# A change to a kernel

A Trainium2 kernel in raw Bass. Each change is traced through the code before it is run; then its result is given, and at the end why.

## The inputs

From the reference program:

~~~python
D_MODEL = 1024
BATCH = 1
SEQ = 256
DEPTH = 1
N_MIXERS = 2
RMS_EPS = 1e-6
GN_EPS = 1e-6
NEG_INF = -1e30
NSA_HEADS = 16
NSA_HEAD_DIM = 64
NSA_KV_GROUPS = 4
NSA_Q_PER_GROUP = NSA_HEADS // NSA_KV_GROUPS
NSA_WIDTH = NSA_HEADS * NSA_HEAD_DIM
NSA_KV_WIDTH = NSA_KV_GROUPS * NSA_HEAD_DIM
CMP_BLOCK = 32
CMP_STRIDE = 16
CMP_HIDDEN = 256
SLC_BLOCK = 64
SLC_TOPN = 16
SLC_Q_BLOCK = 32
WIN_SIZE = 512
WIN_Q_BLOCK = 128
FORCED_SCORE = 1e3
NSA_PROJ = NSA_WIDTH + 6 * NSA_KV_WIDTH + 3 * NSA_HEADS + 3 * NSA_WIDTH
REL_BUCKETS = 32
REL_MAX_DIST = 128
RET_HEADS = 4
RET_QK_DIM = 256
RET_V_DIM = 512
RET_QK_WIDTH = RET_HEADS * RET_QK_DIM
RET_WIDTH = RET_HEADS * RET_V_DIM
RET_CHUNK = 128
ROPE_BASE = 10000.0
RET_PROJ = 2 * RET_QK_WIDTH + 2 * RET_WIDTH
DEPTH_2 = 2
D_MIX = D_MODEL
SB_WIDTH = D_MIX // 2
CONV_WIDTH = D_MIX - SB_WIDTH
SB_HEAD_DIM = 64
SB_HEADS = SB_WIDTH // SB_HEAD_DIM
CONV_K = 3
Q_BLOCK = 128
D_FF = 7 * D_MODEL // 2
N_EXPERTS = 8
TOP_K = 2
def setup_inputs(seed=0):
    out = dict(first_inputs(seed))
    for name, value in second_inputs(seed + 1).items():
        if name != "x":
            out[name + "_2"] = value
    return out
def setup_inputs(seed=0):
    import zlib
    import numpy as np
    out = dict(_drawn_inputs(seed))
    spreads = {}
    factors = {'q_norm_g_2': 5.585,
     'k_norm_g_2': 4.736,
     'conv_b_2': 3.216,
     'attn_out_g_2': 2.892,
     'ple_norm_g_2': 81.075,
     'conv_out_g_2': 3.533,
     'ffn_norm_g_2': 4.069}
    for name, (base, spread) in spreads.items():
        noise = np.random.default_rng([zlib.crc32(name.encode()), seed]).standard_normal(out[name].shape)
        drawn = base * np.exp(spread * noise) if base else spread * noise
        out[name] = __import__('jax').numpy.asarray(drawn.astype(out[name].dtype))
    for name, factor in factors.items():
        out[name] = (out[name] * factor).astype(out[name].dtype)
    return out
~~~

## The kernel

This version passes the check below. Parts that the changes do not touch are left out, as marked.

~~~python
from contextlib import ExitStack
import numpy as np
import concourse.bass as bass
from concourse import mybir
F32 = mybir.dt.float32
F32R = mybir.dt.float32r
I32 = mybir.dt.int32
U32 = mybir.dt.uint32
ALU = mybir.AluOpType
ACT = mybir.ActivationFunctionType
AX = mybir.AxisListType.X
P = 128
S = 256
NT = S // P
# ... lines 15 to 17 left out
KU = 4
NH, DH, NG = 16, 64, 4
# ... lines 20 to 28 left out
LREV = 384
SHIFTS = 3
SH = 8
FF = 3584
# ... lines 33 to 38 stand in the diff
AHEAD = SPL - 1
UNITS_ROUND = 2 * NFB * 2 + FF // (KU * P) * 2
BLOCKS_ROUND = 2 * NFB
SMALL_PARTS = (("gains", 7 * KD), ("square", 7 * P), ("tril", 64), ("diag", 8), ("ogain", 2 * KD), ("qkg", 4),
# ... lines 43 to 81 left out
    before = nsa + mix(0) + ffn("dense_w1_2", "dense_w3_2", "dense_w2_2") + ple(0) + mix(1)
    return before, ffn("moe_w1_2", "moe_w3_2", "moe_w2_2"), ple(1)
def first_unit_of():
    at, out = 0, {}
    for name, n in (("kv_c", 2), ("gate", 1), ("q", 4), ("kv_s", 2), ("kv_w_cmp", 6), ("z", 12),
                    ("nsa_out", 4), ("in0", 12), ("o0", 4), ("ffn0", UNITS_ROUND), ("ple0", 6), ("in1", 12),
                    ("o1", 4), ("ffn1", UNITS_ROUND)):
# ... lines 89 to 92 left out
def build(nc, t, out):
    U = first_unit_of()
    B = {}
    nblk = 0
    for name, n in (("kv_c", 1), ("q", 2), ("kv_s", 1), ("kv_w", 1), ("cmp", 1), ("z", 6),
                    ("nsa_out", 2), ("in0", 6), ("o0", 4), ("ffn0", BLOCKS_ROUND), ("ple0", 4),
                    ("in1", 6), ("o1", 4), ("ffn1", BLOCKS_ROUND)):
        B[name] = nblk
# ... lines 101 to 104 left out
    for name, n, units in (("kv_c", 1, 2), ("q", 2, 2), ("kv_s", 1, 2), ("z", 6, 2), ("nsa_out", 2, 2), ("in0", 6, 2), ("o0", 4, 1),
                           ("ffn0", BLOCKS_ROUND, 2), ("in1", 6, 2), ("o1", 4, 1), ("ffn1", BLOCKS_ROUND, 2)):
# ... lines 107 to 118 left out
    before, per_round, after = weight_units()
    assert len(before) == U["ffn1"] and len(per_round) == UNITS_ROUND
    with ExitStack() as ctx:
# ... lines 122 to 140 left out
        ident, ntri, nones, negm, stri, ones, place_ = (part("square")[:, i * P:(i + 1) * P] for i in range(7))
        keep = stri
        tril8, bdiag = part("tril"), part("diag")
        gains = part("gains").rearrange("p (i k) -> p i k", k=KD)
        ogain = part("ogain").rearrange("p (i k) -> p i k", k=KD)
        qkg = part("qkg").rearrange("p (i j) -> p i j", j=2)
        convw = part("convw").rearrange("p (i k j) -> p i k j", i=2, j=4)
# ... lines 148 to 153 stand in the diff
            with ExitStack() as a:
                kc2 = sb("kc2", [P, NT, 2 * NG, 2, DH], scope=a)
                xw = sb("xw", [P, CB, CW], scope=a)
            bias = sb("bias", [P, NH, S], scope=nsa)
# ... lines 158 to 196 left out
        with ExitStack() as mx:
# ... lines 198 to 203 left out
            mixT = sb("mixT", [P, 8, S], scope=mx)
            mixs = sb("mixs", [P, 8, S], scope=mx)
            factor_diag, factor_cols, factor_squares = (mixs[:, j, :] for j in range(3))
            spa = sb("spa", [P, 4, 3 * P], scope=mx)
            spb = sb("spb", [P, 4, 3 * P], scope=mx)
            wT = sb("wT", [P, 4, 3 * P], scope=mx)
# ... lines 210 to 212 left out
            stick_const = sb("stick_const", [P, 4, P], F32R, scope=mx)
# ... lines 214 to 255 left out
        ps = ctx.enter_context(nc.psum_tensor("ps", [P, 8, NB], F32))
# ... lines 257 to 260 left out
        def sem(name, each_round=0):
            per[name] = each_round
            return ctx.enter_context(nc.semaphore(name))
# ... lines 264 to 305 left out
        eps_set = sem("eps_set")
# ... lines 307 to 311 left out
        z_used = sem("z_used")
        y_turned = sem("y_turned")
        qk_squares = sem("qk_squares")
# ... lines 315 to 320 stand in the diff
        conv_high = sem("conv_high")
        conv_low = sem("conv_low")
        pv_copied = sem("pv_copied")
# ... lines 324 to 358 left out
        ln_done = sem("ln_done")
# ... lines 360 to 395 left out
        stick_exp = sem("stick_exp")
        qkT_done = sem("qkT_done")
        mix_squares = sem("mix_squares")
# ... lines 399 to 425 left out
        def turned_place(k, j):
            bank = 4 + j // 2
            return ps[:, bank, (j % 2) * S:(j % 2 + 1) * S]
        def pv_place(j):
            return ps[:, 4 + 2 * j:6 + 2 * j, 3 * P:4 * P]
# ... lines 431 to 440 left out
        def factor(T):
            return st[:, 8 + T:9 + T]
        def unit_columns(v, post):
            if (v >= U["ffn1"]) != post:
                return KU * NB if v >= U["o1"] else before[v][2] * before[v][4]
# ... lines 446 to 515 left out
                sp.dma_start(out[0][T * P:(T + 1) * P, NB:D], h[:, T, NB:D]).then_inc(stored, 16)
            sp.wait_ge(stored, 48)
        @block_.gpsimd
        def _(pool):
# ... lines 520 to 525 stand in the diff
            small(oh_loaded, oh[:], t["c_onehot"])
            small(con_loaded, con[:, FIRST:], t["small"][:, FIRST:])
            small(cmp_loaded, cmpw[:], t["c_cmp"])
            pool.wait_ge(rev_ready, 1)
            pool.dma_start(bias_dram, revb[:].unsqueeze(1).broadcast_to([NH, P, LREV])).then_inc(rev_stored, 16)
            pool.wait_ge(rev_stored, 16)
            pool.wait_ge(window_low, 1)
            pool.dma_start(bias[:], bass.AP(tensor=bias_dram.tensor, offset=P - 1,
                                            ap=[[LREV - 1, P], [P * LREV, NH], [1, S]])).then_inc(bias_loaded, 16)
            pool.wait_ge(o_evac, 1)
            small(postg_loaded, postg[:], t["post_norm_gain"][0:1].broadcast_to([P, D]))
            for i in range(2):
                pool.wait_ge(mixl_done, 2 * i + 2)
                small(p_loaded, pt_in[:], t["pt"][i])
                if i == 0:
# ... lines 541 to 543 left out
                    pool.dma_start(tokens_dram.rearrange("a p d -> p a d"),
                                   zeros[:].unsqueeze(1).broadcast_to([P, 2 * NE + 1, D])).then_inc(rows_cleared, 16)
                    for half in range(2):
                        pool.dma_start(y_dram[half][NE:2 * NE + 1].rearrange("a p n -> p a n"),
                                       zeros[:, 0:NB].unsqueeze(1).broadcast_to([P, NE + 1, NB]))\
# ... lines 549 to 576 left out
            pool.tensor_tensor(h[:], h[:], y_low[:], ALU.add).then_inc(low_added, 1)
# ... lines 578 to 582 left out
        def _(act):
            g = Prog()
            def step(ins):
                g.n += 1
                ins.then_inc(act_step, 1)
                act.wait_ge(act_step, g.n)
            AC = nc.scalar.activation
            def split_to(u, then=None):
                while g.split <= u:
# ... lines 592 to 597 left out
                    for half in range(2):
# ... lines 599 to 606 left out
                        AC(whi[:, v % SPL, c], raw[:, v % RAW, c], ACT.Copy).then_inc(high_done, 1)
                    g.split += 1
            def split_half():
# ... lines 610 to 613 left out
                AC(whi[:, v % SPL, c], raw[:, v % RAW, c], ACT.Copy).then_inc(high_done, 1)
                g.split, g.half = v + half, 1 - half
            def root(k):
                unused = sg[:].rearrange("p a r n -> p (a r n)").rearrange("p (t d) -> p t d", t=NT) if k == 0 else tok
                for i in range(NT):
                    ins = AC(unused[:, i, :], h[:, i, :], ACT.Square, accum_out=st[:, i:i + 1])
                step(ins)
                AC(st[:, 2:4], st[:, 0:2], ACT.Sqrt, scale=1.0 / D, bias=epst[:, 0:1])\
                    .then_inc(root_done, 1)
            def turned_high(k, half):
                for q in range(2):
                    act.wait_ge(h_turned, turned(k, half, q))
                    for j in tiles(half, q):
                        ins = AC(xh[:, j, :], turned_place(k, j), ACT.Copy, scale=gains[:, k, j:j + 1])
                    ins.then_inc(xh_done, 1)
            def start_router(u):
                AC(order[:], part("square")[:, 4 * P:6 * P].rearrange("p (a n) -> p a n", a=2), ACT.Copy)\
# ... lines 631 to 633 left out
                AC(p_high_1[:], pt_in[:], ACT.Copy).then_inc(ph_done, 1)
                split_to(u + 1)
                for half in range(2):
                    b = B["o1"] + 2 + half
                    c = slice(half * NB, (half + 1) * NB)
                    for T in range(NT):
# ... lines 640 to 644 left out
                        ins = AC(tok[:, T, c], h[:, T, c], ACT.Square, accum_out=st[:, o:o + 1])
# ... lines 646 to 648 left out
                    for j in tiles(half, 0):
                        ins = AC(router_x[:, j, :], turned_place(5, j), ACT.Copy, scale=gains[:, 5, j:j + 1])
# ... lines 651 to 653 left out
                for T in range(NT):
                    ins = AC(st[:, 2 + T:3 + T], st[:, 34 + T:35 + T], ACT.Sqrt, scale=1.0 / D,
                             bias=st[:, 36 + T:37 + T])
                ins.then_inc(root_done, 1)
                act.wait_ge(factor_done, 6)
                for T in range(NT):
                    ins = AC(tok[:, T, :], h[:, T, :], ACT.Copy, scale=factor(T))
# ... lines 661 to 671 left out
            def evac(b, dst, src=None, func=ACT.Copy):
                act.wait_ge(half_used, g.through(b))
                AC(dst, both(b) if src is None else src, func).then_inc(banks_free[b % 2], 1)
            def evac_scaled(b, k, dst, n=NB, func=ACT.Copy):
                act.wait_ge(half_used, g.through(b))
                act.wait_ge(factor_done, k + 1)
# ... lines 678 to 684 stand in the diff
                act.wait_ge(xt_loaded[half], 16)
                for q in range(2):
                    for j in tiles(half, q):
                        ins = AC(xh[:, j, :], xt[:, j, :], ACT.Copy, scale=gains[:, 0, j:j + 1])
# ... lines 689 to 697 left out
            for T in range(NT):
                for s in range(2):
                    ins = AC(kc2[:, T, :, s, :], ps[:, pair(b) + T, :].rearrange("p (g d) -> p g d", d=DH), ACT.Copy,
                             scale=factor(T))
            ins.then_inc(banks_free[b % 2], 1)
            act.wait_ge(tab_product, 1)
            AC(revb[:], ps[0:NH, 4, 0:LREV], ACT.Copy).then_inc(rev_ready, 1)
            split_to(U["q"] + 2)
            act.wait_ge(gate_turned, 1)
            for T in range(NT):
                ins = AC(gate[:, T], ps[:, 7, T * 3 * NH:(T + 1) * 3 * NH], ACT.Sigmoid, scale=factor(T))
# ... lines 709 to 713 left out
            AC(xwc[:, :, 0:CW], xw[:], ACT.Copy).then_inc(window_high, 1)
            def evac_kv(i):
                b = B["kv_s"] + i
                act.wait_ge(half_used, g.through(b))
                for T in range(NT):
                    for s in range(2):
                        AC(kd[:, i, T, :, s, :], ps[:, pair(b) + T, 0:NG * DH].rearrange("p (g d) -> p g d", d=DH),
                           ACT.Copy, scale=factor(T))
                    ins = AC(vs[:, i, T, :], ps[:, pair(b) + T, NG * DH:NB], ACT.Copy, scale=factor(T))
# ... lines 723 to 726 left out
            AC(flat(qT[:]), flat(ps[:, 4:8, :]), ACT.Copy).then_inc(qT_done, 1)
# ... lines 728 to 730 left out
            AC(st[:, 60:61], epst[:, 0:1], ACT.Silu)
# ... lines 732 to 735 left out
            AC(kT[:].rearrange("p a g n -> p (a g n)"), flat(ps[:, 4:8, :]), ACT.Copy).then_inc(kT_done, 1)
            split_to(U["z"] + 3)
            act.wait_ge(cmp_logits, 1)
            AC(lc[:], lc[:], ACT.Exp, scale=SC).then_inc(cmp_exp, 1)
            def z_silu(n):
# ... lines 741 to 744 left out
                for T in range(NT):
                    ins = AC(zt[:, T, :], ps[:, z_bank(n) + T, :], ACT.Silu, scale=factor(T))
# ... lines 747 to 751 left out
            def att(i):
                if 1 <= i < 16:
# ... lines 754 to 760 left out
                    AC(pT[:, k % 2, :, 0:T + 1, :], src[:, :, 0:T + 1, :], ACT.Copy).then_inc(pT_done, 1)
# ... lines 762 to 766 left out
                for r in range(RG):
                    ins = AC(sg[:, i % 2, r, 0:nk], sg[:, i % 2, r, 0:nk], ACT.Exp, scale=SC,
                             bias=ast_[:, i, 1, r:r + 1], accum_out=ast_[:, i, 2, r:r + 1])
                ins.then_inc(exp_done, 1)
            def y_high(half):
                act.wait_ge(y_turned, half + 1)
                AC(xh[:, half * KU:(half + 1) * KU, :],
                   ps[:, 4 + 2 * half:6 + 2 * half, :].rearrange("p b (k n) -> p (b k) n", n=S), ACT.Copy)\
# ... lines 775 to 788 left out
            for i in range(2):
# ... lines 790 to 792 left out
                if i:
                    AC(st[:, 22:23], epst[:, 0:1], ACT.Sqrt)
# ... lines 795 to 797 left out
                for T in range(NT):
# ... lines 799 to 801 left out
                    ins = AC(zt[:, T, :], ps[:, pair(b) + T, :], ACT.Square, accum_out=st[:, o:o + 1])
# ... lines 803 to 805 left out
            for T in range(NT):
                ins = AC(st[:, 6 + T:7 + T], st[:, 18 + T:19 + T], ACT.Sqrt, scale=1.0 / D, bias=st[:, 4 + T:5 + T])
            ins.then_inc(post_root, 1)
            def copy_part(b, dst, free, n):
# ... lines 810 to 812 left out
                return AC(dst[:].rearrange("p t n -> p (t n)").rearrange("p (k n) -> p k n", n=S),
                          ps[:, wide(b):wide(b) + 4, S:2 * S], ACT.Copy)
            def dense():
                ub, bb = U["ffn0"], B["ffn0"]
                for f in range(NFB):
                    split_to(ub + 4 * f + 1 + AHEAD)
                    if f == 0:
                        act.wait_ge(factor_spread, 2)
                        AC(dense_cols, spread_place, ACT.Copy).then_inc(factor_copied, 1)
# ... lines 822 to 829 left out
                    AC(flat(hTh[:, f * KU:(f + 1) * KU, :]), flat(ht[:]), ACT.Copy).then_inc(hidden_high, 1)
                split_to(ub + UNITS_ROUND - 1)
            def expert(last_extra):
                ub, bb, fb = U["ffn1"], B["ffn1"], NFB
                def turn(f):
                    act.wait_ge(hidden_turned, g.at(hidden_turned, f + 1))
                    AC(mTh[:, f * KU:(f + 1) * KU, :], ps[:, 6 + f % 2, :].rearrange("p (k n) -> p k n", k=KU),
                       ACT.Copy).then_inc(hidden_high, 1)
# ... lines 838 to 850 left out
                def copy_result(half):
                    act.wait_ge(rows_stored[half], g.at(rows_stored[half], 16))
                    act.wait_ge(half_used, g.at(half_used, 2 * (U["ffn1"] + UNITS_ROUND - 1 + half)))
                    AC(yo[:, half * NB:(half + 1) * NB], ps[:, 4 + half, :], ACT.Copy).then_inc(y_copied, 1)
                split_to(ub + UNITS_ROUND - 1 + AHEAD, lambda: copy_result(0))
                copy_result(1)
            def mix(i):
# ... lines 858 to 864 left out
                for j in range(2):
                    split_to(iu + 2 * j + 1 + AHEAD)
                    evac_scaled(ib + j, 3 * i + 1, qk[:, j])
                    if j == 0:
                        act.wait_ge(factor_spread, 2 * i + 1)
                        AC(factor_cols, ps[:, 4, 0:S], ACT.Copy).then_inc(factor_copied, 1)
                    act.wait_ge(qk_squares, 2 * i + j + 1)
                    AC(qk_ss[:, j], qk_ss[:, j], ACT.Sqrt, scale=1.0 / DH, bias=epst[:, 0:1])\
# ... lines 873 to 875 left out
                AC(stick_const[:], part("square")[:, 0:4 * P].rearrange("p (a n) -> p a n", a=4), ACT.Copy)\
# ... lines 877 to 879 left out
                ou = U[f"o{i}"]
                split_to(iu + 10)
                def log_part(hb):
# ... lines 883 to 892 stand in the diff
                    if n:
                        act.wait_ge(pv_done, n)
                    AC(wT[:], ps[:, 4:8, 0:3 * P], ACT.Exp).then_inc(stick_exp, 1)
# ... lines 896 to 911 stand in the diff
                split_to(ou + 2)
                act.wait_ge(pv_copied, i + 1)
# ... lines 914 to 922 stand in the diff
                             scale=ogain[:, i, 2 + j:3 + j])
                ins.then_inc(mixh_done, 1)
                for j in range(2):
                    ins = AC(mixs[:, 2 + j, :].rearrange("p (t n) -> p t n", t=NT), pv_place(j), ACT.Square)
                ins.then_inc(mix_squares, 1)
                act.wait_ge(mix_sums, 2 * i + 2)
                AC(st[:, 26:28], ps[:, 7, 0:NT], ACT.Sqrt, scale=1.0 / NB, bias=epst[:, 0:1]).then_inc(mix_root, 1)
            def ple():
# ... lines 931 to 933 left out
                AC(ptTh[:], pt_in[:], ACT.Copy).then_inc(ph_done, 1)
                split_to(ub + 3)
                evac_scaled(bb, 3, pg[:, 0], func=ACT.Sigmoid)
                split_to(ub + 6)
                turned_high(4, 0)
                evac_scaled(bb + 2, 3, pg[:, 1], func=ACT.Sigmoid)
            def last_ple():
# ... lines 941 to 950 left out
                evac_scaled(bb + 2, 6, pg[:, 0], func=ACT.Sigmoid)
                b = bb + 3
                for T in range(NT):
                    act.wait_ge(gate_row, T + 1)
                    AC(pg[:, 1, T], ps[:, pair(b) + T, :], ACT.Sigmoid, scale=factor(T)).then_inc(gate_row_made, 1)
# ... lines 956 to 963 left out
            for T in range(NT):
                ins = AC(gw[:, T], gw[:, T], ACT.Exp, scale=factor(T))
            ins.then_inc(gate_exp, 1)
            def split_gathered(n):
                for half in range(2):
                    act.wait_ge(gathered, g.at(gathered, 2 * n + half + 1))
                    for j in range(half * KU, (half + 1) * KU):
                        ins = AC(xgh[:, j, :], gathered_place(j), ACT.Copy, scale=gains[:, 5, j:j + 1])
# ... lines 972 to 984 left out
        def _(dve):
            g = Prog()
            def step(ins):
                g.n += 1
                ins.then_inc(dve_step, 1)
                dve.wait_ge(dve_step, g.n)
# ... lines 991 to 1008 left out
            def invert_root(k):
                dve.wait_ge(root_done, k + 1)
                V.reciprocal(st[:, 8:10], st[:, 2:4]).then_inc(factor_done, 1)
# ... lines 1012 to 1047 left out
            V.tensor_tensor(fold, ident[:, 0:NG * NC_], ident[:, CW:CW + NG * NC_], ALU.add).then_inc(fold_set, 1)
# ... lines 1049 to 1117 left out
            def att(i):
                if i < 16:
# ... lines 1120 to 1125 left out
                    for r in range(RG):
                        hh = grp * RG + r
                        bank = 4 + 2 * (i % 2) + r % 2
# ... lines 1129 to 1139 left out
                if i >= 2 and (i - 2) % 2:
# ... lines 1141 to 1151 left out
                    V.tensor_tensor(
                        ob[:, T, half * NB:(half + 1) * NB].rearrange("p (h d) -> p h d", d=DH),
                        ps[:, 2 + (k // 2) % 2, :].rearrange("p (h d) -> p h d", d=DH),
                        gs.unsqueeze(2).broadcast_to([P, 8, DH]), ALU.mult).then_inc(o_evac, 1)
            def z_product(n):
# ... lines 1157 to 1162 left out
                else:
                    step(V.tensor_tensor(ob[:, :, c], zt[:], ob[:, :, c], ALU.mult))
                    V.tensor_tensor(y[:, :, c], y[:, :, c], ob[:, :, c], ALU.add).then_inc(z_used, 1)
# ... lines 1166 to 1188 left out
            for i in range(2):
# ... lines 1190 to 1198 left out
                if i == 0:
                    dve.wait_ge(post_squares, 2)
                    V.tensor_scalar(st[:, 4:6], st[:, 4:6], 1.0 / D, EPS, ALU.mult, ALU.add).then_inc(post_summed, 1)
# ... lines 1202 to 1213 left out
            def dense():
# ... lines 1215 to 1218 left out
                def add_part(b, dst, part, n):
                    dve.wait_ge(part, n)
                    return V.tensor_tensor(dst, ps[:, wide(b):wide(b) + 4, 0:S], dst, ALU.add)
# ... lines 1222 to 1225 left out
                for f in range(NFB):
# ... lines 1227 to 1234 left out
                    else:
                        add_part(b, gate_, gate_part, f).then_inc(banks_free[b % 2], 1)
# ... lines 1237 to 1246 left out
                    add_part(b, hidden, hidden_part, f + 1).then_inc(banks_free[b % 2], 1)
# ... lines 1248 to 1253 left out
                for j in range(2):
                    dve.wait_ge(half_used, 2 * (U["ple0"] - 1 + j))
                    c = slice(j * NB, (j + 1) * NB)
                    for T in range(NT):
                        ins = V.tensor_tensor(h[:, T, c], h[:, T, c], dense_out(T, j), ALU.add)
# ... lines 1259 to 1289 left out
            def mix(i):
# ... lines 1291 to 1302 left out
                for j in range(2):
# ... lines 1304 to 1306 left out
                    V.tensor_reduce(qk_ss[:, j].rearrange("p t h -> p (t h)"),
                                    sq[:].rearrange("p t (h d) -> p (t h) d", d=DH), AX, ALU.add)\
# ... lines 1309 to 1312 left out
                    V.tensor_tensor(v, v, qk_ss[:, j].rearrange("p t h -> p (t h)").unsqueeze(2)
                                    .broadcast_to([P, NT * SH, DH]), ALU.mult).then_inc(qk_normed, 1)
# ... lines 1315 to 1323 left out
                step(V.tensor_tensor(uT[:], uT[:], factor_squares.unsqueeze(1).broadcast_to([P, 4, S]), ALU.mult))
                def softplus(hb):
                    n = 2 * i + hb
# ... lines 1327 to 1339 stand in the diff
                b = ib + 4
                dve.wait_ge(banks_free[(ib + 3) % 2], g.freed(ib + 3))
                dve.wait_ge(half_used, g.through(b))
# ... lines 1343 to 1346 left out
                for j in range(4):
                    ins = V.tensor_scalar(cv[:, j, :], cu[:, j, 0:S], convw[:, i, j, 0:1], convw[:, i, j, 3:4],
                                          ALU.mult, ALU.add)
                step(ins)
                for k in (1, 2):
                    for j in range(4):
                        ins = V.scalar_tensor_tensor(out=cv[:, j, :], in0=cu[:, j, k:k + S],
                                                     scalar=convw[:, i, j, k:k + 1], in1=cv[:, j, :],
                                                     op0=ALU.mult, op1=ALU.add)
                    step(ins)
                step(V.tensor_tensor(cv[:], cv[:], factor_cols.unsqueeze(1).broadcast_to([P, 4, S]), ALU.mult))
# ... lines 1358 to 1360 left out
                V.tensor_tensor(mixT[:, 4:8, :],
                                ps[:, pair(b):pair(b) + 2, :].rearrange("p b (k n) -> p (b k) n", n=S),
                                cv[:], ALU.mult).then_inc(banks_free[b % 2], 1)
                def low_part(j0, j1, src, semaphore):
                    for j in range(j0, j1):
# ... lines 1366 to 1371 left out
                def mixed(j):
                    return mixT[:, j, :].rearrange("p (t n) -> p t n", t=NT)
                def add_part(b):
                    j = (b - B[f"o{i}"]) % 2
                    dve.wait_ge(half_used, g.through(b))
                    for T in range(NT):
                        c = slice(j * NB, (j + 1) * NB)
                        ins = V.scalar_tensor_tensor(out=h[:, T, c], in0=ps[:, pair(b) + T, :],
                                                     scalar=st[:, 28 + T:29 + T], in1=h[:, T, c], op0=ALU.mult,
                                                     op1=ALU.add)
# ... lines 1382 to 1390 stand in the diff
                dve.wait_ge(mix_root, 2 * i + 1)
                step(V.reciprocal(st[:, 28:30], st[:, 26:28]))
                add_part(B[f"o{i}"])
                split_to(ou + 2)
                dve.wait_ge(mixh_first, i + 1)
                low_part(0, 2, mixed, mixl_done)
# ... lines 1397 to 1404 stand in the diff
                dve.wait_ge(banks_free[(B[f"o{i}"] + 1) % 2], g.freed(B[f"o{i}"] + 1))
                step(V.reciprocal(st[:, 28:30], st[:, 26:28]))
                if i == 0:
                    for j in range(2):
                        add_part(B["o0"] + 2 + j)
# ... lines 1410 to 1419 stand in the diff
                    V.tensor_scalar(st[:, 36:38], st[:, 32:34], 1.0 / D, EPS, ALU.mult, ALU.add)\
                        .then_inc(router_mean, 1)
                    add_part(B["o1"] + 3)
                    router_columns(1)
            def ple():
# ... lines 1425 to 1432 left out
                for j in range(2):
# ... lines 1434 to 1442 left out
                    V.tensor_tensor(h[:, :, c], h[:, :, c], pm[:, 0], ALU.add).then_inc(h_half, 1)
# ... lines 1444 to 1447 left out
            def add_last(half):
                c = slice(half * NB, (half + 1) * NB)
                dve.wait_ge(y_fetched[half], 32)
                for T in range(NT):
                    ins = V.scalar_tensor_tensor(out=h[:, T, c], in0=y_last[:, T, c], scalar=gk[:, 1, T:T + 1],
                                                 in1=h[:, T, c], op0=ALU.mult, op1=ALU.add)
                ins.then_inc(h_combined, 1)
            def last_ple():
# ... lines 1456 to 1469 left out
                V.tensor_tensor(h[:, :, 0:NB], h[:, :, 0:NB], pm[:, 0], ALU.add).then_inc(h_half, 1)
                for T in range(NT):
                    dve.wait_ge(gate_row_made, T + 1)
                    step(V.tensor_tensor(pm[:, 1, T], pm[:, 1, T], pg[:, 1, T], ALU.mult))
                    V.tensor_tensor(h[:, T, NB:D], h[:, T, NB:D], pm[:, 1, T], ALU.add).then_inc(h_last, 1)
# ... lines 1475 to 1484 left out
            other = lg[:].unsqueeze(2).broadcast_to([P, NT, NE, NE])
            own = lg[:].unsqueeze(3).broadcast_to([P, NT, NE, NE])
            lower = tril8.rearrange("p (a b) -> p a b", a=NE).unsqueeze(1).broadcast_to([P, NT, NE, NE])
# ... lines 1488 to 1490 left out
            step(V.tensor_tensor(cmpa[:], cmpa[:], cmpb[:], ALU.add))
            step(V.tensor_reduce(rank[:].rearrange("p t e -> p (t e)"),
                                   cmpa[:].rearrange("p t a b -> p (t a) b"), AX, ALU.add))
            V.tensor_scalar(sel[:], rank[:], 2.0, None, ALU.is_lt).then_inc(sel_done, 1)
            chosen = sel[:].bitcast(F32)
            step(V.tensor_reduce(st[:, 12:14], lg[:], AX, ALU.max))
            V.tensor_tensor(gw[:], lg[:], st[:, 12:14].unsqueeze(2).broadcast_to([P, NT, NE]), ALU.subtract)\
# ... lines 1498 to 1500 left out
            step(V.scalar_tensor_tensor(out=slot[:], in0=ps[:, 1, 0:NT * NE].rearrange("p (t e) -> p t e", t=NT),
                                        scalar=1.0, in1=chosen, op0=ALU.add, op1=ALU.mult))
# ... lines 1503 to 1506 left out
            def count_rounds():
# ... lines 1508 to 1511 left out
                step(V.tensor_scalar(cnt[:, NE + 2:NE + 3], cnt[:, NE + 1:NE + 2], float(NE), None, ALU.add))
                V.tensor_copy(nround[:], cnt[0:1, NE + 2:NE + 3]).then_inc(rounds_known, 1)
            def make_rows():
                low, high = rowf[:, 0], rowf[:, 1]
                step(V.tensor_scalar(low, slot[:], float(P + 1), float((NE - 1) * P), ALU.is_ge, ALU.mult))
                step(V.tensor_tensor(low, low, slot[:], ALU.add))
                step(V.scalar_tensor_tensor(out=low, in0=place_[:, 0:NE].unsqueeze(1).broadcast_to([P, NT, NE]),
                                            scalar=float(P), in1=low, op0=ALU.mult, op1=ALU.add))
# ... lines 1520 to 1524 left out
                V.tensor_tensor(low, low, ends[:, 0].unsqueeze(2).broadcast_to([P, NT, NE]), ALU.is_equal)
                step(V.tensor_tensor(high, high, ends[:, 1].unsqueeze(2).broadcast_to([P, NT, NE]), ALU.is_equal))
                V.tensor_scalar(rowi[:, 0], ends[:, 0], float(2 * NE * P), None, ALU.add)
# ... lines 1528 to 1562 left out
        def _(pe):
# ... lines 1564 to 1608 left out
            def block(u, b, hi, lo, kt=KD, n=NB, nt=NT, units=None, norm=None, between=None):
                bank = pair(b)
# ... lines 1611 to 1857 left out
            def unit_T(u, b, v, norm=None):
# ... lines 1859 to 1861 left out
                for half in range(2):
# ... lines 1863 to 1866 left out
                    if norm is not None:
# ... lines 1868 to 1875 left out
                        for k in ks:
                            kk = v * KU + k
                            for c in range(4):
                                o = ps[:, pair(b) + c // 2, (c % 2) * S:(c % 2 + 1) * S]
                                mm(o, wl[:, k, c * P:(c + 1) * P], xh[:, kk, :], start=False, stop=False,
                                   skip_group_check=True)
# ... lines 1882 to 1890 left out
                    for k in ks:
                        kk = v * KU + k
                        for c in range(4):
                            o = ps[:, pair(b) + c // 2, (c % 2) * S:(c % 2 + 1) * S]
                            w_ = wh[:, k, c * P:(c + 1) * P]
                            mm(o, w_, xh[:, kk, :], start=kk == 0 and c % 2 == 0, stop=False, skip_group_check=True)
                            mm(o, w_, xl[:, kk, :], start=False, stop=False, skip_group_check=True)
                    pe.wait_ge(low_done, g.at(low_done, 2 * u + half + 1))
                    for k in ks:
                        kk = v * KU + k
                        for c in range(4):
                            o = ps[:, pair(b) + c // 2, (c % 2) * S:(c % 2 + 1) * S]
                            ins = mm(o, wl[:, k, c * P:(c + 1) * P], xh[:, kk, :], start=False,
                                     stop=kk == KD - 1, skip_group_check=True)
                    ins.then_inc(half_used, 1)
            def wide_unit(u, b, v):
# ... lines 1907 to 1909 left out
                for half in range(2):
                    ks = range(half * KU // 2, (half + 1) * KU // 2)
                    pe.wait_ge(high_done, g.at(high_done, 2 * u + half + 1))
                    for k in ks:
                        kk = v * KU + k
                        for c in range(4):
                            mm(ps[:, wide(b) + c, :], wh[:, k, c * P:(c + 1) * P],
                               xx[:, kk].rearrange("p a n -> p (a n)"), start=kk == 0, stop=False,
                               skip_group_check=True)
                    pe.wait_ge(low_done, g.at(low_done, 2 * u + half + 1))
                    for k in ks:
                        kk = v * KU + k
                        for c in range(4):
                            ins = mm(ps[:, wide(b) + c, 0:S], wl[:, k, c * P:(c + 1) * P], xh[:, kk, :], start=False,
                                     stop=kk == KD - 1, skip_group_check=True)
                    ins.then_inc(half_used, 1)
            def dense():
# ... lines 1927 to 1931 left out
                mm(spread_place, ones, dense_diag, start=True, stop=True).then_inc(factor_spread, 1)
# ... lines 1933 to 1979 left out
            def mix(i):
# ... lines 1981 to 1985 left out
                for j in range(3):
                    block(iu + 2 * j, ib + j, *X, norm=3 * i + 1 if j == 0 else None)
                    if j == 0:
                        pe.wait_ge(factor_diag_done, 2 * i + 1)
                        mm(ps[:, 4, 0:S], ones, factor_diag, start=True, stop=True).then_inc(factor_spread, 1)
# ... lines 1991 to 1994 left out
                        for T in range(NT):
                            ins = turn(ps[:, 4 + 2 * j + a // 2, (a % 2) * S + T * P:(a % 2) * S + (T + 1) * P],
                                       qk[:, j, T, a * P:(a + 1) * P])
# ... lines 1998 to 2004 stand in the diff
                        mm(ps[:, 4 + a, 0:S], qkT[q, 1, hh // 2, 0:P], qkT[q, 0, hh // 2, :], start=True,
                           stop=False, skip_group_check=True)
                        ins = mm(ps[:, 4 + a, S:S + P], qkT[q, 1, hh // 2, P:S], qkT[q, 0, hh // 2, P:S],
# ... lines 2008 to 2040 stand in the diff
                    if 0 in halves:
                        start_block(b)
                    products(U[f"o{i}"] + j, KU, NB, *X, 0 if j < 2 else KU,
                             [ps[:, pair(b) + T, :] for T in range(NT)], True, True, middle, halves)
                unit_T(iu + 6, ib + 3, 0)
                unit_T(iu + 7, ib + 3, 1)
                pe.wait_ge(qkT_done, i + 1)
                scores(0)
                unit_T(iu + 8, ib + 4, 0)
                unit_T(iu + 9, ib + 4, 1)
# ... lines 2051 to 2061 stand in the diff
                pe.wait_ge(conv_sums_copied, i + 1)
                project(1, (0,))
                stick(1)
                project(1, (1,))
# ... lines 2066 to 2075 stand in the diff
                pe.wait_ge(h_ready, 4 + 1)
                block(ub, bb, *X, norm=3)
                pe.wait_ge(h_ready, 4 + 2)
                pe.wait_ge(pl_done, 1)
# ... lines 2080 to 2118 left out
            for half in range(2):
# ... lines 2120 to 2124 left out
                for k in range(half * KU, (half + 1) * KU):
                    for T in range(NT):
                        ins = mm(ps[:, 4, T * NE:(T + 1) * NE], router_x[:, k, T * P:(T + 1) * P], rw[:, k, :],
                                 start=k == 0 and T == 0, stop=k == KD - 1, skip_group_check=True)
            ins.then_inc(router_logits, 1)
            keep_busy(5, U["ffn1"])
            pe.wait_ge(banks_free[(B["o1"] + 2) % 2], g.freed(B["o1"] + 2))
            pe.wait_ge(banks_free[(B["o1"] + 3) % 2], g.freed(B["o1"] + 3))
# ... lines 2133 to 2178 left out
def square_constants():
    i = np.arange(P)
    r, c = i[:, None], i[None, :]
    parts = [r == c, -1.0 * (r >= c), -np.ones((P, P)), np.where(r >= c, -1e30, 0.0), r < c,
# ... lines 2183 to 2204 left out
    before, per_round, after = weight_units()
# ... lines 2206 to 2282 left out
~~~

## The check

Each version is built for the chip and then run in the instruction-level simulator with its race detector on. The run must end, and the outputs must be finite and agree with the reference within bounds. A version can fail by a data race, a semaphore race, a deadlock, NaN or inf, wrong values, a read of memory that it has not written, or a refusal by the build. The simulator fills memory that was never written with NaN and refuses most reads of bytes that still belong to an earlier tile.

## Change 1, to the kernel above

~~~diff
--- before.py
+++ after.py
@@ -33,6 +33,7 @@
 NFB = FF // NB
 NE = 8
 EPS = 1e-6
+TINY = 1e-14
 RAW = 6
 SPL = 3
 WARM = 14
@@ -148,6 +149,7 @@
         rw = part("rw").rearrange("p (k e) -> p k e", e=NE)
         st = sb("st", [P, 64])
         epst = sb("epst", [P, 1])
+        tinyt = st[:, 62:63]
         nround = sb("nround", [1, 1], I32)
         fill("common_end", 256 + 32 + 32)
         with ExitStack() as nsa:
@@ -315,6 +317,7 @@
         z_scores = sem("z_scores")
         sp_done = sem("sp_done")
         stick_done = sem("stick_done")
+        squares_added = sem("squares_added")
         pv_done = sem("pv_done")
         mix_sums = sem("mix_sums")
         conv_sums_copied = sem("conv_sums_copied")
@@ -520,6 +523,7 @@
             def small(semaphore, dst, src):
                 pool.dma_start(dst, src).then_inc(semaphore, 16)
             pool.memset(epst[:], EPS).then_inc(eps_set, 1)
+            pool.memset(tinyt, TINY).then_inc(eps_set, 1)
             pool.memset(whi[:, U["gate"] % SPL, KD * 3 * NH:KD * 3 * NH + P - 3 * NH].bitcast(F32), 0.0).then_inc(gate_pad_set, 1)
             pool.memset(wlo[:, U["gate"] % SPL, KD * 3 * NH:KD * 3 * NH + P - 3 * NH].bitcast(F32), 0.0).then_inc(gate_pad_set, 1)
             pool.wait_ge(unit_loaded[1], 16)
@@ -678,7 +682,7 @@
                 for T in range(NT):
                     ins = AC(dst[:, T], ps[:, pair(b) + T, 0:n], func, scale=factor(T))
                 ins.then_inc(banks_free[b % 2], 1)
-            act.wait_ge(eps_set, 1)
+            act.wait_ge(eps_set, 2)
             AC(st[:, 60:61], epst[:, 0:1], ACT.Copy)
             act.wait_ge(first_gain_loaded, 16)
             for half in range(2):
@@ -883,10 +887,10 @@
                     n = 2 * i + hb
                     act.wait_ge(z_scores, n + 1)
                     if n:
-                        act.wait_ge(sp_done, n)
-                    step(AC(spa[:], ps[:, 4:8, 0:3 * P], ACT.Abs))
-                    step(AC(spa[:], spa[:], ACT.Exp, scale=-1.0))
-                    AC(spa[:], spa[:], ACT.Ln, bias=ones[:, 0:1]).then_inc(ln_done, 1)
+                        act.wait_ge(sp_done, 2 * n)
+                    step(AC(spa[:], ps[:, 4:8, 0:3 * P], ACT.Sigmoid, scale=-1.0))
+                    for a in (0, 2):
+                        AC(spa[:, a:a + 2], spa[:, a:a + 2], ACT.Ln, bias=tinyt).then_inc(ln_done, 1)
                 def stick_weights(hb):
                     n = 2 * i + hb
                     act.wait_ge(stick_done, n + 1)
@@ -896,16 +900,15 @@
                 log_part(0)
                 split_to(ou + 1)
                 stick_weights(0)
-                act.wait_ge(pv_done, 2 * i + 1)
-                for j in range(2):
-                    ins = AC(mixT[:, j, :].rearrange("p (t n) -> p t n", t=NT), pv_place(j), ACT.Copy)
-                ins.then_inc(pv_copied, 1)
                 act.wait_ge(banks_free[(ib + 5) % 2], g.freed(ib + 5))
                 for part_ in range(2):
                     for j in range(KU + 2 * part_, KU + 2 * part_ + 2):
                         ins = AC(xh[:, mix_tile(j), :], mixT[:, j, :], ACT.Copy, scale=ogain[:, i, j:j + 1])
                     ins.then_inc(conv_high, 1)
-                AC(mixs[:, KU:2 * KU], mixT[:, KU:2 * KU], ACT.Square).then_inc(mix_squares, 1)
+                act.wait_ge(pv_done, 2 * i + 1)
+                for j in range(2):
+                    ins = AC(mixT[:, j, :].rearrange("p (t n) -> p t n", t=NT), pv_place(j), ACT.Copy)
+                ins.then_inc(pv_copied, 1)
                 log_part(1)
                 act.wait_ge(conv_sums_copied, i + 1)
                 AC(st[:, 26:28], st[:, 24:26], ACT.Sqrt, scale=1.0 / NB, bias=epst[:, 0:1]).then_inc(mix_root, 1)
@@ -914,9 +917,9 @@
                 for j in range(2):
                     ins = AC(xh[:, mix_tile(j), :], mixT[:, j, :], ACT.Copy, scale=ogain[:, i, j:j + 1])
                 ins.then_inc(mixh_first, 1)
+                stick_weights(1)
                 AC(mixs[:, 0:2], mixT[:, 0:2], ACT.Square)
                 split_to(ou + 3)
-                stick_weights(1)
                 act.wait_ge(pv_done, 2 * i + 2)
                 for j in range(2):
                     ins = AC(xh[:, mix_tile(2 + j), :].rearrange("p (t n) -> p t n", t=NT), pv_place(j), ACT.Copy,
@@ -1327,13 +1330,14 @@
                     dve.wait_ge(z_scores, n + 1)
                     if n:
                         dve.wait_ge(stick_done, n)
-                    dve.wait_ge(ln_done, n + 1)
-                    step(V.scalar_tensor_tensor(out=spb[:], in0=ps[:, 4:8, 0:3 * P], scalar=0.0, in1=spa[:],
-                                                  op0=ALU.max, op1=ALU.add))
-                    for c in (0, 2 * P):
-                        ins = V.tensor_tensor(spb[:, :, c:c + P], spb[:, :, c:c + P],
-                                              keep.unsqueeze(1).broadcast_to([P, 4, P]), ALU.mult)
-                    ins.then_inc(sp_done, 1)
+                    for a in (0, 2):
+                        dve.wait_ge(ln_done, 2 * n + a // 2 + 1)
+                        step(V.scalar_tensor_tensor(out=spb[:, a:a + 2], in0=spa[:, a:a + 2], scalar=-1.0,
+                                                    in1=ps[:, 4 + a:6 + a, 0:3 * P], op0=ALU.mult, op1=ALU.max))
+                        for c in (0, 2 * P):
+                            ins = V.tensor_tensor(spb[:, a:a + 2, c:c + P], spb[:, a:a + 2, c:c + P],
+                                                  keep.unsqueeze(1).broadcast_to([P, 2, P]), ALU.mult)
+                        ins.then_inc(sp_done, 1)
                 split_to(iu + 10)
                 softplus(0)
                 split_to(iu + 11)
@@ -1382,9 +1386,16 @@
                         if T == 0 and b == B["o1"] + 3:
                             ins.then_inc(h_row, 1)
                     ins.then_inc(banks_free[b % 2], 1)
+                def add_squares(j0, n):
+                    if n == 2:
+                        dve.wait_ge(mix_squares, i + 1)
+                    step(V.tensor_tensor(mixs[:, j0:j0 + 2], mixs[:, j0:j0 + 2], mixs[:, j0 + 2:j0 + 4], ALU.add))
+                    V.tensor_tensor(mixs[:, j0], mixs[:, j0], mixs[:, j0 + 1], ALU.add).then_inc(squares_added, 1)
                 for part_ in range(2):
                     dve.wait_ge(conv_high, 2 * i + part_ + 1)
                     low_part(KU + 2 * part_, KU + 2 * part_ + 2, mixed, conv_low)
+                step(V.tensor_tensor(mixs[:, KU:2 * KU], mixT[:, KU:2 * KU], mixT[:, KU:2 * KU], ALU.mult))
+                add_squares(KU, 1)
                 dve.wait_ge(mix_sums, 2 * i + 1)
                 V.tensor_copy(st[:, 24:26], ps[:, pair(B[f"o{i}"] + 1), 0:NT]).then_inc(conv_sums_copied, 1)
                 softplus(1)
@@ -1397,8 +1408,9 @@
                 split_to(ou + 3)
                 add_part(B[f"o{i}"] + 1)
                 dve.wait_ge(mixh_done, i + 1)
-                dve.wait_ge(mix_squares, 2 * i + 2)
+                dve.wait_ge(mix_squares, i + 1)
                 low_part(2, 4, lambda j: pv_place(j - 2), mixl_done)
+                add_squares(0, 2)
                 k, nu = 3 * i + 2, U[f"ffn{i}"]
                 dve.wait_ge(mix_root, 2 * i + 2)
                 dve.wait_ge(banks_free[(B[f"o{i}"]) % 2], g.freed(B[f"o{i}"]))
@@ -1410,10 +1422,10 @@
                         split_to(nu + j)
                         turned_low(k, j)
                 else:
+                    add_part(B["o1"] + 2)
                     split_to(nu)
                     dve.wait_ge(ph_done, 2)
                     V.tensor_tensor(p_low_1[:], pt_in[:], p_high_1[:].bitcast(F32), ALU.subtract).then_inc(pl_done, 1)
-                    add_part(B["o1"] + 2)
                     split_to(nu + 1)
                     router_columns(0)
                     dve.wait_ge(router_squares, 1)
@@ -1998,7 +2010,7 @@
                 ins.then_inc(qk_turned, 1)
                 def scores(hb):
                     if hb:
-                        pe.wait_ge(pv_copied, i + 1)
+                        pe.wait_ge(stick_exp, 2 * i + 1)
                     for a in range(4):
                         hh = hb * 4 + a
                         q = slice((hh % 2) * DH, (hh % 2 + 1) * DH)
@@ -2008,33 +2020,34 @@
                                  start=False, stop=False, skip_group_check=True)
                     ins.then_inc(z_scores, 1)
                 def stick(hb):
-                    pe.wait_ge(sp_done, 2 * i + hb + 1)
                     pe.wait_ge(stick_const_set, i + 1)
                     for a in range(4):
+                        pe.wait_ge(sp_done, 2 * (2 * i + hb) + a // 2 + 1)
                         for o, w_, x in (((0, S), ntri, (0, S)), ((S, S + P), ntri, (S, S + P)),
                                          ((P, S), nones, (S, S + P)), ):
                             mm(ps[:, 4 + a, o[0]:o[1]], w_, spb[:, a, x[0]:x[1]], start=False, stop=False,
                                skip_group_check=True)
-                        for c in (0, S):
-                            ins = mm(ps[:, 4 + a, c:c + P], stick_const[:, 0, :], stick_const[:, 3, :], start=False, stop=c == S,
-                                     skip_group_check=True)
+                        ins = mm(ps[:, 4 + a, :].rearrange("p (c n) -> p c n", n=S)[:, :, 0:P], stick_const[:, 0, :],
+                                 stick_const[:, 3, :].unsqueeze(1).broadcast_to([P, 2, P]), start=False, stop=True,
+                                 skip_group_check=True)
                     ins.then_inc(stick_done, 1)
                 def pv(hb):
                     pe.wait_ge(stick_exp, 2 * i + hb + 1)
+                    if hb:
+                        pe.wait_ge(pv_copied, i + 1)
                     for a in range(4):
                         hh = hb * 4 + a
                         q = slice((hh % 2) * DH, (hh % 2 + 1) * DH)
                         o = [ps[q, 4 + 2 * (a // 2) + T, 3 * P:4 * P] for T in range(NT)]
                         v_ = [v2[:, T, hh * DH:(hh + 1) * DH] for T in range(NT)]
-                        mm(o[0], v_[0], wT[:, a, 0:P], start=True, stop=True, skip_group_check=True)
-                        mm(o[1], v_[0], wT[:, a, P:S], start=True, stop=False, skip_group_check=True)
+                        mm(o[0], v_[0], wT[:, a, 0:P], start=hb == 1, stop=True, skip_group_check=True)
+                        mm(o[1], v_[0], wT[:, a, P:S], start=hb == 1, stop=False, skip_group_check=True)
                         ins = mm(o[1], v_[1], wT[:, a, S:S + P], start=False, stop=True, skip_group_check=True)
                     ins.then_inc(pv_done, 1)
                 def sums(bank, j0):
                     for T in range(NT):
-                        for j in range(j0, j0 + KU):
-                            ins = mm(ps[:, bank, T:T + 1], mixs[:, j, T * P:(T + 1) * P], ones[:, 0:1],
-                                     start=j == j0, stop=j == j0 + KU - 1)
+                        ins = mm(ps[:, bank, T:T + 1], mixs[:, j0, T * P:(T + 1) * P], ones[:, 0:1],
+                                 start=True, stop=True)
                     ins.then_inc(mix_sums, 1)
                 def project(j, halves=(0, 1), middle=None):
                     b = B[f"o{i}"] + j
@@ -2051,11 +2064,11 @@
                 unit_T(iu + 10, ib + 5, 0)
                 stick(0)
                 unit_T(iu + 11, ib + 5, 1)
+                scores(1)
                 pv(0)
-                scores(1)
                 pe.wait_ge(conv_low, 2 * i + 1)
                 project(0, (0,))
-                pe.wait_ge(mix_squares, 2 * i + 1)
+                pe.wait_ge(squares_added, 2 * i + 1)
                 sums(pair(B[f"o{i}"] + 1), KU)
                 pe.wait_ge(conv_low, 2 * i + 2)
                 project(0, (1,))
@@ -2066,10 +2079,10 @@
                 pv(1)
                 pe.wait_ge(mixl_done, 2 * i + 1)
                 project(2, (0,))
-                pe.wait_ge(mix_squares, 2 * i + 2)
                 pe.wait_ge(mixl_done, 2 * i + 2)
+                project(2, (1,))
+                pe.wait_ge(squares_added, 2 * i + 2)
                 sums(7, 0)
-                project(2, (1,))
                 project(3, middle=lambda: turn_rows(3 * i + 2, 0))
             def ple():
                 ub, bb = U["ple0"], B["ple0"]
~~~

### Trace

1. The hunks in order:
- `TINY = 1e-14`, and `tinyt = st[:, 62:63]`.
- New semaphore `squares_added`.
- GpSimd memsets `tinyt`; ACT waits `eps_set` 2.
- `log_part` becomes Sigmoid(-z), then Ln in halves on `spa`; the `ln_done` and `sp_done` counts double.
- ACT makes the conv tiles of `xh` before copying pv; the conv square leaves ACT.
- ACT runs `stick_weights(1)` before `split_to(ou + 3)`.
- DVE `softplus` runs in halves over banks 4-5 and 6-7.
- DVE squares and adds `mixs` planes; `mix_squares` now counts one per mix.
- DVE moves `add_part(B["o1"] + 2)` earlier.
- PE: `scores(1)` waits `stick_exp` and precedes `pv(0)`; `stick` waits per half and merges two mask matmuls; `pv` uses `start=hb == 1`; `sums` reads one plane; `sums(7, 0)` moves after `project(2, (1,))`.

2. Who fills `tinyt`? `pool.memset(tinyt, TINY).then_inc(eps_set, 1)` is the second of two increments, and ACT waits for 2 at its start, well before the Ln. Column 62 lies inside the 64 columns. Printed uses of `st` reach columns 0-37 and 60:61; some uses are left out. No printed line overwrites 62.

3. The arithmetic: is `max(-ln(sigmoid(-z) + 1e-14), z)` softplus?
- For z = 0: -ln(0.5) = 0.693.
- For z = 25: sigmoid is 1.4e-11, the tiny term lowers the result by about 7e-4, and the max restores z = 25.
- For z = 60: the Ln gives 32.2 and the max gives 60.
- For z = -20: about 0, with an absolute error near 1e-7.

The Ln argument never reaches zero, so no inf arises. What remains is the relative accuracy of Sigmoid in its low tail, for z about 10 to 20. The Trainium skill gives Sigmoid a ULP budget of 40 as a target, which speaks for relative accuracy there.

4. Halved softplus, n = 0, 1, 3.
- ACT increments `ln_done` twice per n. DVE waits 2n + 1 and 2n + 2: 1, 2; 3, 4; 7, 8.
- `sp_done` likewise gains two, and ACT's `act.wait_ge(sp_done, 2 * n)` protects `spa`.
- `dve.wait_ge(stick_done, n)` protects `spb`.
- PE's `2 * (2 * i + hb) + a // 2 + 1` gives 1, 1, 2, 2 for the first call and 7, 7, 8, 8 for the last.

While PE writes banks 4 and 5, DVE may still read banks 6 and 7, which are different banks. The scalar_tensor_tensor has one SBUF and one PSUM tensor input, which is legal. Its `step` orders the masking after it.

5. Merged mask matmul: `ps[:, 4 + a, :]` viewed with n = 256 and cut to 0:128 gives columns 0:128 and 256:384. The former loop over `c in (0, S)` wrote exactly these. The moving operand has shape [128, 2, 128], 256 columns, within one bank. A zero step in a free dimension of the moving operand is an ordinary element step.

6. Does `pv(0)` with `start=False` accumulate onto old data?
- Just before it, `scores(1)` issues `ps[:, 4 + a, 0:S]` with `start=True` for a = 0..3, with 128 output partitions. The Trainium skill (PSUM) says such a matmul clears the bits of the whole 2 KiB bank in the written quadrants.
- Columns 384:512 of banks 4-7 therefore have clear bits. For a = 0, `o[0]` in bank 4 and `o[1]` in bank 5 on partitions 0:64 overwrite, and the second `o[1]` matmul adds.
- a = 1 uses partitions 64:128, other quadrants. a = 2, 3 use banks 6 and 7.
- The bits that `scores(1)` set on columns 0:384 are untouched, so `stick(1)` still accumulates onto the scores.

With `start=True` here instead, the bits of the second scores would be cleared; the flag choice avoids that. `pv(1)` uses `start=True` after `stick_exp` 2i + 2, when the logits have been read.

7. Can `scores(1)` overwrite logits in use? It waits `stick_exp` 2i + 1, after the Exp has read columns 0:384. DVE's last read of those banks preceded `sp_done`, which `stick(0)` waited for. `wT` is held by `act.wait_ge(pv_done, n)` before the next Exp.

8. Does ACT's pv copy collide with PE in banks 4-7? The copy follows `pv_done` 2i + 1. The next PE writes there are `stick(1)`, which needs `sp_done`, hence `ln_done`, hence a Sigmoid placed after the copy on ACT's strict FIFO and waited for by `step`. `log_part(1)` also follows the copy, so it does not meet `pv(0)`. DVE enters only after the Ln. `pv(1)` waits `pv_copied`. Every pairing is ordered.

9. Squares.
- DVE squares `mixT[:, 4:8]` after `conv_high` 2i + 2, adds planes 4:6 += 6:8, then 4 += 5, and increments. PE's wait of `squares_added` 2i + 1 covers the read of plane 4.
- Later ACT writes planes 0:2, then 2:4, and increments `mix_squares` once per mix (1, then 2). DVE waits i + 1 and folds into plane 0. PE waits 2i + 2.
- Planes 0-2 also hold `factor_diag`, `factor_cols` and `factor_squares`. DVE's last use of `factor_cols` precedes the bank release that ACT waited for, and PE's use of `factor_diag` precedes that.
- `mix_sums` still gains two per mix, and the next mix's DVE writes come after `mix_root` 2i + 2.

10. `sums(7, 0)` writes bank 7, which holds pv results. ACT's reads end before `mix_squares`; DVE's `low_part(2, 4)` precedes `add_squares(0, 2)` on its queue. `squares_added` 2i + 2 covers both. Each T has a single start/stop matmul, so nothing accumulates across T.

11. Is there a cycle?
- PE after `scores(1)` and `pv(0)` needs `conv_low` 2i + 1. ACT gives `conv_high` before its pv wait, and DVE follows without needing pv.
- DVE then waits `mix_sums` 2i + 1, which PE reaches after `squares_added` 2i + 1, already incremented.
- ACT's `stick_weights(1)` needs `stick(1)`. PE needs `conv_sums_copied`, `sp_done` and `project(1, (0,))`, none of which needs unit ou + 3, now split later. DVE's `mixh_first` wait comes after `softplus(1)`, and ACT gives `mixh_first` before `stick_weights(1)`.
- After `pv(1)`, PE's `project(2, (1,))` needs `mixl_done` 2i + 2, whose DVE path runs through `add_part(o1)` of finished projections and `mixh_done`.

The chain moves forward.

12. The moved `add_part(B["o1"] + 2)` needs `project(2)` and the reciprocal before it, and the earlier `add_part(B["o1"])`, whose `banks_free` wait also stands before it. `p_low_1` now follows later; PE's `project(2)` does not need unit `nu`. Part of `start_router` is left out, but its printed `ph_done` increment precedes its reads of `h`.

13. Forecast: no fault found. The riskiest access is the `pv(0)` write without a start, closed by the `start=True` of all four banks in `scores(1)` just before it. Remaining doubt lies in Sigmoid's tail and the unseen uses of `st` column 62. The version is expected to pass.

Verdict before the run: it passes the check (chance of passing: 82 in 100).

### Result

The version passed the check. It also gave the right result on a Trainium2 chip.

## Why change 1 passed

A near version deadlocked:

~~~text
DeadlockException: Deadlock detected!
simulate(): machine quiescent with 10 timeline(s) still parked — deadlock:
  Core 0: DVE waits for ACT, ACT waits for PE, PE waits for DVE.
  The program has branches, so an instruction said to be still to come may never run.
  Core 0: DVE is stuck at I-3481 (TensorScalarPtr, kernel.py:1371): mix_squares (Sem249) is 1 and must be >= 2. ACT I-2221 (Activation, kernel.py:929) would add 1, but comes 323 instructions after I-1717, where ACT is stuck.
[cut]
~~~

From that version to this one:

~~~diff
--- before.py
+++ after.py
@@ -1409,5 +1409,5 @@
                 add_part(B[f"o{i}"] + 1)
                 dve.wait_ge(mixh_done, i + 1)
-                dve.wait_ge(mix_squares, 2 * i + 2)
+                dve.wait_ge(mix_squares, i + 1)
                 low_part(2, 4, lambda j: pv_place(j - 2), mixl_done)
                 add_squares(0, 2)
~~~

The easiest place to break is the recounted `mix_squares`. The change removes ACT's conv square, `AC(mixs[:, KU:2 * KU], mixT[:, KU:2 * KU], ACT.Square).then_inc(mix_squares, 1)`, so each mix now gives one increment, after ACT's squares into `mixs[:, 2 + j, :]`. `dve.wait_ge(mix_squares, i + 1)` asks for 1 and then 2, which matches.

The near version kept `2 * i + 2` there. In mix 0 it asks for 2, while ACT gives only 1 before mix 1. The message shows this: DVE is stuck with `mix_squares` at 1, needing 2, and the next increment, ACT I-2221, lies 323 instructions beyond I-1717, where ACT is stuck. Without DVE's `low_part(2, 4, ...)`, `mixl_done` does not reach 2, so PE likely stops at `pe.wait_ge(mixl_done, 2 * i + 2)` and ACT likely at `mix_sums`; the message names neither wait.

The rule comes from the code: a wait's threshold must not exceed the increments that can come before it.

The other risk, `pv(0)` without a start, is held by `scores(1)`. Its `start=True` clears the has-written bits of banks 4 to 7 over all quadrants (the Trainium skill's PSUM page), so the first pv matmul on each output overwrites.

The trace in hindsight. The forecast was right. Step 9 decided it: "increments `mix_squares` once per mix (1, then 2). DVE waits i + 1". It did not say that the older threshold would deadlock. Steps 6 to 8 close the PSUM risks; recounted, four banks are started by `scores(1)`, and the `sp_done` waits are 1, 1, 2, 2 first and 7, 7, 8, 8 last.

Step 3 rested on a targeted ULP budget for Sigmoid; steps 2 and 12 rested partly on left-out lines. The pass in the simulator and the right result on the chip settle the Sigmoid tail and `st` column 62 for these inputs.

To carry over. When a change removes one of a semaphore's increments per pass, recount every wait on that semaphore for the first and last pass. When a matmul's start flag is dropped, find the matmul just before it that clears the same bank and quadrants.
